# A change to a kernel

A Trainium2 kernel in raw Bass. Each change is traced through the code before it is run; then its result is given, and at the end why.

## The inputs

From the reference program:

~~~python
D_MODEL = 1024
BATCH = 1
SEQ = 2048
DEPTH = 1
DEC_BATCH = 8
DEC_SEQ = 8
PAST_LEN = 4096
PAGE_SIZE = 128
HEAD_DIM = 64
ATTN_WIDTH = D_MODEL // 2
N_HEADS = ATTN_WIDTH // HEAD_DIM
N_KV_HEADS = 2
Q_PER_KV = N_HEADS // N_KV_HEADS
KV_WIDTH = N_KV_HEADS * HEAD_DIM
N_IDX_HEADS = 4
IDX_DIM = 64
TOPK_MAX = 256
Q_BLOCK = 128
ROPE_THETA = 10000.0
SSM_WIDTH = D_MODEL - ATTN_WIDTH
SSM_GROUP = 16
N_SSM_GROUPS = SSM_WIDTH // SSM_GROUP
SSM_STATE = 64
DT_MIN = 1e-3
DT_MAX = 1e-1
D_FF = 4 * D_MODEL
RMS_EPS = 1e-6
NEG = -1e30
OFF_Q = 0
OFF_K = OFF_Q + ATTN_WIDTH
OFF_V = OFF_K + KV_WIDTH
OFF_QI = OFF_V + KV_WIDTH
OFF_KI = OFF_QI + N_IDX_HEADS * IDX_DIM
OFF_WI = OFF_KI + IDX_DIM
OFF_U = OFF_WI + N_IDX_HEADS
IN_WIDTH = OFF_U + SSM_WIDTH
kernel_name = 'hymba_dsa_s5_decoder_step'
~~~

The reference program's inputs, by name, type and shape:

~~~text
x_prompt: float32 [1, 2048, 1024]
x_sample: float32 [8, 8, 1024]
cache_k: float32 [1, 320, 128, 2, 64]
cache_v: float32 [1, 320, 128, 2, 64]
cache_kidx: float32 [1, 320, 128, 64]
state_ssm_re: float32 [1, 8, 32, 64]
state_ssm_im: float32 [1, 8, 32, 64]
page_table: int32 [8, 32]
norm_mix_pre: float32 [1, 1024]
w_in: float32 [1, 1024, 1604]
lambda_re: float32 [1, 32, 64]
lambda_im: float32 [1, 32, 64]
log_dt: float32 [1, 32]
b_re: float32 [1, 32, 64, 16]
b_im: float32 [1, 32, 64, 16]
c_re: float32 [1, 32, 16, 64]
c_im: float32 [1, 32, 16, 64]
d_skip: float32 [1, 512]
w_glu: float32 [1, 512, 512]
b_glu: float32 [1, 512]
w_out: float32 [1, 1024, 1024]
norm_mix_post: float32 [1, 1024]
norm_ffn_pre: float32 [1, 1024]
w_up: float32 [1, 1024, 4096]
w_down: float32 [1, 4096, 1024]
norm_ffn_post: float32 [1, 1024]
~~~

## The kernel

This version passes the check below. Parts that the changes do not touch are left out, as marked.

~~~python
from contextlib import ExitStack
import numpy as np
import concourse.bass as bass
from concourse import mybir
from concourse.alu_op_type import AluOpType as ALU
ACT = mybir.ActivationFunctionType
AX = mybir.AxisListType
F32 = mybir.dt.float32
F32R = mybir.dt.float32r
I32 = mybir.dt.int32
BF16 = mybir.dt.bfloat16
I8 = mybir.dt.int8
P = 128
D = 1024
KD = D // P
SEQ = 2048
NPT = SEQ // P
NT = NPT + 1
NTOK = NT * P
DECB, DECT = 8, 8
NS = DECB * DECT
PAST = 4096
PAGE = 128
NPAGE = PAST // PAGE
HD = 64
# ... lines 26 to 31 left out
GP = G // 2
CH = 8
# ... lines 34 to 36 left out
DFF = 4096
# ... lines 38 to 41 left out
DT, MAG, TH, K1, K2, RS, RC, SIN, COS, AR, AI, DEN, CR, CI, X, Y_, W_, R8, PR, PI_, NAI = range(21)
# ... lines 43 to 53 left out
def project_inputs(nc, A, ident, out_ok, stored, par):
    with ExitStack() as ctx:
        sb = lambda n, s, d=F32: ctx.enter_context(nc.sbuf_tensor(n + "_sb1", s, d))
        sem = lambda n: ctx.enter_context(nc.semaphore(n))
# ... lines 58 to 101 left out
        with nc.Block() as block:
# ... lines 103 to 166 left out
            def _(act):
# ... lines 168 to 189 left out
                def keep_transposes(t):
# ... lines 191 to 198 left out
                    if t == NT - 1:
                        act.activation(q_s[:], pt[0][:], ACT.Copy).then_inc(te_ok, 1)
                        act.activation(k_s[:], pt[1][:, 0, :], ACT.Copy).then_inc(te_ok, 1)
                for k in range(KD):
                    act.wait_ge(w_scaled, k + 1)
                    act.activation(w_hi[:, k, :], w_raw[:, k % 2, :], ACT.Copy).then_inc(w_hi_ok, 1)
                    if k == 1:
                        square_and_high(0)
                for t in range(NT):
# ... lines 208 to 215 left out
                    elif t == 6:
                        act.wait_ge(angles_ok, 1)
                        act.activation(par.S(MAG), par.S(X), ACT.Exp).then_inc(trig_ok, 1)
# ... lines 219 to 222 left out
            def _(dve):
                def low_part(t):
                    dve.wait_ge(xhi_ok, t + 1)
                    dve.tensor_tensor(xT_lo[:, t % 2], xT[:, t % 2], xT_hi[:, t % 2].bitcast(F32),
                                      ALU.subtract).then_inc(xlo_ok, 1)
# ... lines 228 to 232 left out
                def turned_low(t):
# ... lines 234 to 237 left out
                    dve.tensor_tensor(ql[:, s], pt[0][:], qh[:, s].bitcast(F32), ALU.subtract).then_inc(turned_lo, 1)
                    dve.wait_ge(te_ok, 4 * t + 4)
                    dve.tensor_tensor(kl[:, s], pt[1][:, 0, :], kh[:, s].bitcast(F32), ALU.subtract).then_inc(turned_lo, 1)
# ... lines 241 to 281 left out
                for k in range(KD):
# ... lines 283 to 286 left out
                    dve.tensor_tensor(w_lo[:, k, :], w_raw[:, k % 2, :], w_hi[:, k, :].bitcast(F32),
                                      ALU.subtract).then_inc(w_lo_ok, 1)
# ... lines 289 to 390 left out
        self.eng, self.sem, self.n = eng, sem, 0
# ... lines 392 to 408 left out
class Parameters:
    NAMES = ("lam_re", "lam_im", "log_dt", "b_re", "b_im", "c_re", "c_im", "d_skip")
    AT = (0, 5 * (NT - 4), 9 * (NT - 4), 9 * (NT - 4) + 28, 186, DECB * NPAGE)
    def __init__(self, nc, A, ctx, room):
        sb = lambda n, s, d=F32: room.enter_context(nc.sbuf_tensor(n + "_par", s, d))
# ... lines 414 to 416 left out
        self.ld, self.pages_ld, self.keys_sp, self.keys_pool, self.z_pool, *self.kic_ld = (
            ctx.enter_context(nc.semaphore(n)) for n in ("par_ld", "pages_ld", "keys_sp", "keys_pool", "z_pool", "kic_ld0", "kic_ld1", "kic_ld2"))
# ... lines 419 to 431 left out
def state_space(nc, A, ident, fin_st, par):
    NSC = 2 * DECB
    CT, AT = (P, P, NSC), (0, P, 2 * P)
    NALL = 2 * P + NSC
    HG = GP // 2
    BT_END, W0_END, KT_END, Y = 32, 48, 56, 72
    with ExitStack() as ctx:
        sb = lambda n, s, d=F32: ctx.enter_context(nc.sbuf_tensor(n + "_sb2", s, d))
        sem = lambda n: ctx.enter_context(nc.semaphore(n))
        br, bi, cr, ci, dsk = (par.tile[n] for n in ("b_re", "b_im", "c_re", "c_im", "d_skip"))
        T = sb("T", [P, 2, GP, P])
# ... lines 443 to 450 left out
        MT = sb("MT", [P, G, CH * GC])
# ... lines 452 to 454 left out
        H = sb("H", [P, 2, GP, NALL])
# ... lines 456 to 458 left out
        U = [z.rearrange("p (j c) -> p j c", j=CH) for z in (flat(MT[:]), flat(H[:, 1])[:, 0:4096], mix[:, 4096:8192])]
# ... lines 460 to 477 left out
        with nc.Block() as block:
# ... lines 479 to 483 left out
            def _(sp):
                for t, n in enumerate(CT):
                    sp.dma_start(U[t][0:n], A["u_d"][AT[t] * CH:(AT[t] + n) * CH, :].rearrange("(n j) c -> n j c", j=CH)).then_inc(u_ld[t], 16)
# ... lines 487 to 492 left out
                for k, name in ((0, "h0_re"), (1, "h0_im")):
                    sp.dma_start(H[:, k, :, 2 * P:NALL], A[name]).then_inc(h0_ld, 16)
# ... lines 495 to 524 left out
            def _(act):
# ... lines 526 to 532 left out
                for t, n in enumerate(CT):
                    act.wait_ge(u_ld[t], 16)
                    act.activation(Ur[t][0:n].rearrange("p (g j c) -> p j g c", g=G, c=GC), U[t][0:n].rearrange("p j (g c) -> p j g c", c=GC),
                                   ACT.Copy).then_inc(ur_ok, 1)
# ... lines 537 to 650 left out
            def _(pe):
                filled = [0]
                def bank():
                    i = filled[0]
                    filled[0] += 1
                    if i >= 8:
                        pe.wait_ge(bank_free, i - 7)
                    return ps[i % 8]
# ... lines 659 to 706 left out
def blend(nc, A, ident, par):
    NG, NU, KQ = 4, DFF // P, 2
    ND = NU // KQ
    RING = 3
# ... lines 711 to 738 left out
    KC = 512
    PPC, NC, NK, NPAIR = KC // PAGE, PAST // KC, PAST + DECT, DECB // 2
# ... lines 741 to 751 left out
    def feed_units(g):
        T = nt(g)
        out = [(("W", g, 0, i), 5.4) for i in range(T)]
        at = [(2 * i, ("W", g, 1, i), 0.0) for i in range(T)] + [(2 * i + 12, ("N", g, i), 0.0) for i in range(T)]
        at += [(2 * i + 3 + k, ("M", g, i, k), 0.0) for i in range(T) for k in range(9)]
        out += [(u, c) for _, u, c in sorted(at, key=lambda x: (x[0], x[1][0] != "W", x[1][2]))]
        for j in range(NU):
            out += [(("U", g, j), 5.4)]
            if j % 2 and j >= 3:
# ... lines 761 to 766 stand in the diff
        out, a, b, i = [], 0.0, 0.0, 0
        for u, c in main:
            out.append(u)
# ... lines 770 to 790 left out
    before = {u: None for u in feed}
    before.update(zip(queued[1:], queued))
    splits_at = {u: [] for u in feed}
    feats_at = {u: [] for u in feed}
    for g in range(NG):
# ... lines 796 to 798 left out
        else:
            at = [("D", g - 1, ND - 2, 2), ("D", g - 1, ND - 2, 3), ("D", g - 1, ND - 1, 0), ("D", g - 1, ND - 1, 1)]
# ... lines 801 to 846 left out
    bank_no, freed_by, n_free = {}, [], {"act": 0, "dve": 0}
    def fill(key, engine):
        bank_no[key] = len(freed_by)
        n_free[engine] += 1
        freed_by.append((engine, n_free[engine]))
    tiles_of = lambda g: range(nt(g))
# ... lines 853 to 858 stand in the diff
            fill(u, "act")
        elif u[0] == "N":
# ... lines 861 to 867 stand in the diff
        elif u[0] == "D":
            for h, i in down_banks(u[1])[2 * u[3]:2 * u[3] + 2]:
                key = ("D", u[1], u[2], h, i)
                sum_by[key] = "act" if h or beside_search(u) else "dve"
                fill(key, sum_by[key])
                if u[2] and sum_by[key] == "act":
# ... lines 874 to 884 stand in the diff
    steps = {"M": {0: sq_no, 5: sq_no, 1: mean_no, 6: mean_no, 2: root_no, 7: root_no, 3: rs_no, 8: rs_no},
             "E": {0: sq_no, 1: mean_no, 2: root_no, 3: rs_no}}
# ... lines 887 to 893 left out
    turn_s = {t: n for n, t in enumerate(t for ts in SELECT for t in ts)}
# ... lines 895 to 929 left out
    with ExitStack() as ctx:
# ... lines 931 to 938 left out
        ctx.enter_context(nc.sbuf_tensor("arena", [P, (SIDE + MAIN + 2048 + 64) // 4], F32))
        at = [base]
        def place_at(n, s, d=F32, size=-1):
            t = nc.alloc_sbuf_tensor_at(n + "_b", s, d, offset=at[0])
            n = size if size >= 0 else int(np.prod(s[1:])) * (2 if d == BF16 else 4)
            at[0] += n + -n % 32
            return t
        X = [place_at(f"x_{n}", [P, KD, 512], F32R) for n in ("hi", "lo")]
        H = place_at("h", [P, 8 * 512], F32R)
        DN = place_at("dn", [P, 8 * 512], F32R)
        UP = place_at("up", [P, 4 * D], F32R)
        raw = place_at("raw", [P, 4, D])
        acc4 = place_at("acc", [P, 4, D])
        hr = place_at("hr", [P, 2, 512])
# ... lines 953 to 959 left out
        at[0] = side
# ... lines 961 to 967 left out
        end_s = at[0]
        at[0] = side
# ... lines 970 to 976 left out
        nmx = place_at("nmx", [P, 2])
        rsum = place_at("rsum", [P, 2, NH])
# ... lines 979 to 986 stand in the diff
        assert max(end_s, end_a, at[0]) <= base + SIDE + MAIN + 2048, (end_s - base, end_a - base, at[0] - base)
        SLOTS = 9
        assert base <= par.kic_at
        kic, at[0] = par.kic, par.kic_at + 3 * DECB * KC * 4
        rl = place_at("rl", [P, 4, KC])
        sjunk_a, sjunk = place_at("sjunk_a", [NS, CUT], BF16), place_at("sjunk", [NS, NK], BF16)
        assert at[0] <= base + 8 * KB * SLOTS
        at[0] = base
        kv = place_at("kv", [P, SLOTS, 2, PPC, 2, P])
        after_kv, at[0] = at[0], base + 8 * KB
        zb, sob, wglu = place_at("zb", [P, 2, 4, CH, 64]), place_at("sob", [P, 2, 4, 64, CH]), place_at("wglu", [P, 4, 512])
        gate, bglu = place_at("gate", [P, 2, 512]), place_at("bglu", [P, 4])
        assert at[0] <= base + 56 * KB
        at[0] = after_kv
# ... lines 1001 to 1008 left out
        wcol, sel, wsel = place_at("wcol", [P, 2]), place_at("sel", [P, 2, NS]), place_at("wsel", [P, 2, NS])
        newmask = place_at("newmask", [NS, DECT])
        spt = place_at("spt", [1, DECB * NPAGE], I32)
        q16, qz = place_at("q16", [P, 4, P]), place_at("qz", [P, DECB, NKV, QPK, DECT])
        rep32, rep = place_at("rep32", [NS, DECB, NS]), place_at("rep", [NS, DECB, NS], BF16)
# ... lines 1014 to 1016 left out
        assert at[0] <= base + MAIN, at[0] - base
        acc = lambda i: acc4[:, i, :] if i < 4 else accs[:]
        up = lambda c: (UP[:, (c % 2) * D:(c % 2) * D + D], UP[:, (2 + c % 2) * D:(3 + c % 2) * D])
        def dn(m, c):
            z = UP if m == ND - 1 else DN
# ... lines 1022 to 1028 stand in the diff
                return FS[:, 0], FS[:, 1]
            z = (DN if i < 2 else H)[:].rearrange("p (i x k q) -> p i x k q", i=2, x=2, q=P)
            return z[:, i % 2, 0], z[:, i % 2, 1]
# ... lines 1032 to 1035 left out
        junk = hr[:].rearrange("p a n -> p (a n)")
        def split_of(x):
            if x[0] == "wo":
                return X[0][:, x[3]], X[1][:, x[3]]
            return up(x[2]) if x[0] == "u" else dn(x[2] // 2, x[2] % 2)
        def split_after(x):
            kind, g = x[0], x[1]
            if kind == "wo":
                if x[2]:
                    return full_at(("W", g, 0, nt(g) - 1))
# ... lines 1046 to 1051 stand in the diff
        sem = lambda n: ctx.enter_context(nc.semaphore(n + "_b"))
        pst = lambda n, s: ctx.enter_context(nc.psum_tensor(n, s, F32))
        ring = [pst(f"r{i}", [P, 512]) for i in range(RING)]
        sc = [pst(f"sc{i}", [P, 512]) for i in range(2)]
        tr = [pst(f"tr{i}", [P, 512]) for i in range(2)]
        po = pst("po", [P, NH, HD])
        sring = [*sc, *tr]
        raw_ld, wo_ld = [sem(f"raw_ld{i}_") for i in range(4)], [sem(f"wo_ld{i}_") for i in range(8)]
# ... lines 1060 to 1066 stand in the diff
        x2_st, y_st = [sem(f"x2_st{i}_") for i in range(5)], [sem(f"y_st{i}_") for i in range(5)]
        qi_ld, mask_st = [sem("qi_ld0_"), sem("qi_ld1_")], [sem("mask_st0_"), sem("mask_st1_")]
        s_full, s_free, comb_ok, causal_ok, trial_ok, count_ok, mask_ok, own = (
# ... lines 1070 to 1084 left out
        def summed(eng, key):
            if sum_by[key] == "dve":
                eng.wait_ge(free_dve, freed_by[bank_no[key]][1])
            elif key[2] == 0:
                eng.wait_ge(free_act, freed_by[bank_no[key]][1])
            else:
                eng.wait_ge(add_pool, add_no[key])
# ... lines 1092 to 1124 left out
        with nc.Block() as block:
            @block.sync
            def _(sp):
                def load(x):
                    wait(sp, lo_ok, behind_of[x])
                    kind, g = x[0], x[1]
# ... lines 1131 to 1133 left out
                    else:
                        if x[2] == 3 and kind == "u":
                            sp.wait_ge(xn_ok, last_tile(g))
                        sp.dma_start(raw_of(x), A["w_up" if kind == "u" else "w_down"][x[2]]).then_inc(raw_ld[slot_of[x]], 16)
# ... lines 1138 to 1145 left out
                def load_x(g, i):
                    t = tile0(g) + i
                    if i == 0:
                        wait(sp, add_pool, adds_of[g - 1] if g else 0)
# ... lines 1150 to 1154 left out
                def feed_part(u):
                    kind, g = u[0], u[1] if len(u) > 1 else 0
# ... lines 1157 to 1176 left out
                    if kind == "M" and u[3] == 5:
                        t = tile0(g) + u[2]
                        sp.wait_ge(res_ok, t + 1)
                        sp.dma_start(x2_d[t], acc(u[2])).then_inc(x2_st[u[2]], 16)
# ... lines 1181 to 1185 left out
                    if kind == "E" and is_last(u):
                        sp.wait_ge(ring_full, all_down(g, ND - 1))
                        for i in tiles_of(g):
                            dst = UP[:, i * D:(i + 1) * D].bitcast(F32) if i < 4 else xs[:]
                            if i == 4:
                                sp.wait_ge(res_ok, last_tile(g))
                            sp.dma_start(dst, x2_d[tile0(g) + i]).then_inc(x2_ld, 16)
                    if kind == "E" and u[3] == 4:
# ... lines 1194 to 1196 left out
                        dst, src = (A["y_p"][t * P:(t + 1) * P, :], acc(i)) if t < NPT else (A["y_s"], acc(i)[0:NS, :])
                        sp.dma_start(dst, src).then_inc(y_st[i], 16)
# ... lines 1199 to 1265 left out
                for dst, name in ((q16, "q_s_d"), (rep32, "rep")):
                    sp.dma_start(dst[:], A[name]).then_inc(ss_ld, 16)
# ... lines 1268 to 1289 left out
                for u in plan:
# ... lines 1291 to 1324 left out
                    elif u[0] == "Z":
                        for i in range(5):
                            sp.wait_ge(y_st[i], 16 * (NG if i < 4 else 1))
# ... lines 1328 to 1330 left out
            def _(pe):
                def bank(key):
                    n = bank_no[key]
                    if n >= RING:
                        engine, v = freed_by[n - RING]
                        pe.wait_ge(free[engine], v)
                    return ring[n % RING]
                def project_out(g, h, i):
# ... lines 1339 to 1342 left out
                    for k in range(KD):
                        if i == 0:
                            pe.wait_ge(lo_ok, split_no["wo", g, h, k])
                        for n, (f, w) in enumerate(((fh, X[0]), (fh, X[1]), (fl, X[0]))):
                            mm = pe.matmul(x[:], f[:, k], w[:, k], start=k == n == 0, stop=(k, n) == (KD - 1, 2))
                    mm.then_inc(ring_full, 1)
                def turn_x(g, i):
                    pe.wait_ge(xn_ok, tile0(g) + i + 1)
                    for b in range(2):
                        x = bank(("N", g, i, b))
                        for a in range(4):
                            mm = pe.transpose(x[:, a * P:(a + 1) * P], acc(i)[:, (4 * b + a) * P:(4 * b + a + 1) * P], ident[:])
                        mm.then_inc(ring_full, 1)
                def go_up(g, j):
                    if j == 0:
# ... lines 1358 to 1382 stand in the diff
                def index(s, p, k):
                    ts = SELECT[s]
                    if p >= len(ts) or k % piece_step(p) or k // piece_step(p) >= len(pieces(ts[p])):
# ... lines 1386 to 1390 left out
                    rows = slice(HD * (h % 2), HD * (h % 2) + HD)
# ... lines 1392 to 1487 left out
                def sample_values(r, c):
                    if c <= NC:
# ... lines 1490 to 1494 left out
                        for k in range(PPC if c < NC else 1):
                            at_ = c * KC + k * P
# ... lines 1497 to 1526 left out
                def sample_part(u):
# ... lines 1528 to 1540 left out
                    elif u[0] == "SO" and u[2] == 1:
                        pe.wait_ge(so2_ok, 8 * (u[1] + 1))
                        pe.transpose(ring[0][:, 0:P], o2[:].rearrange("p k d -> p (k d)"), ident[:]).then_inc(st_full, 1)
                for u in plan:
# ... lines 1545 to 1556 left out
                    elif u[0] == "N":
                        turn_x(*u[1:])
                    elif u[0] == "U":
# ... lines 1560 to 1565 stand in the diff
                    s = slot_of[x]
                    act.wait_ge((wo_ld if x[0] == "wo" else raw_ld)[s], 16 * turn_of[x])
                    wait(act, ring_full, split_after(x))
                    if x[0] == "u" and x[2] < 2 and x[1]:
                        act.wait_ge(y_ok, tile0(x[1]))
                    act.activation(split_of(x)[0], raw_of(x), ACT.Copy).then_inc(hi_ok, 1)
                def feature(g, i):
                    wait(act, ring_full, all_down(g - 1, ND - 2 if i < 2 else ND - 1) if g else 0)
                    n = feat_no[g, i]
                    for k in range(2):
                        act.wait_ge(f_ld[k], 16 * (n // 2 + 1))
                        act.activation(feat(i)[0][:, 4 * k:4 * k + 4], f_in[:, k], ACT.Copy).then_inc(f_hi, 1)
                def square_sum(u):
                    x = norm_of(u)
                    wait(act, ss_ok, sq_no[x] - 1)
                    act.activation(junk, acc(u[2]), ACT.Square, accum_out=ssum[:, col_of[x]:col_of[x] + 1]).then_inc(ss_ok, 1)
# ... lines 1582 to 1586 left out
                def behind(u):
                    if u is None:
                        return
                    kind = u[0]
                    if kind == "W":
                        g, h, i = u[1:]
                        act.wait_ge(ring_full, full_at(u))
                        wait(act, y_st[i], 16 * g if i < 4 else 0)
                        act.activation(acc(i)[:, 512 * h:512 * h + 512], ring[bank_no[u] % RING][:], ACT.Copy).then_inc(free_act, 1)
                    elif kind == "N":
                        g, i = u[1:]
# ... lines 1598 to 1612 stand in the diff
                            key = ("D", g, m, h, i)
                            if sum_by[key] != "act":
                                continue
                            act.wait_ge(ring_full, full_at(key))
                            if m == 0:
                                dst = acc(i)[:, 512 * h:512 * h + 512]
                            else:
# ... lines 1620 to 1635 stand in the diff
                    for x in splits_at[u]:
                        split(x)
                    behind_late(before[u])
                    for f in feats_at[u]:
                        feature(*f)
                    if kind == "M" and u[3] == 0:
                        act.wait_ge(free_act, freed_by[bank_no["W", g, 1, u[2]]][1])
                        wait(act, h_lo_ok, hid_done(g - 1, NU - 1) if g else 0)
                        square_sum(u)
                    elif kind == "M" and u[3] == 5:
                        act.wait_ge(res_ok, tile0(g) + u[2] + 1)
                        square_sum(u)
                    elif kind == "E" and u[3] == 0:
                        act.wait_ge(h_lo_ok, hid_done(g, NU - 1))
# ... lines 1650 to 1655 stand in the diff
                def count_upper(t, i):
                    n = turn_s[t]
                    if i == 0:
# ... lines 1659 to 1662 left out
                def select_part(s, p, k):
# ... lines 1664 to 1666 left out
                    if p < len(ts) and k % piece_step(p) == 0 and k // piece_step(p) < len(pieces(ts[p])):
# ... lines 1668 to 1671 left out
                        for b in range(2 * u, min(2 * u + 2, banks(t))):
                            i, w = index_bank[t, h, b], part_w(width(t), 512, b)
                            act.wait_ge(s_full, i + 1)
                            act.activation(relu[:, r % 2, 512 * (b - 2 * u):512 * (b - 2 * u) + w], sring[i % SRING][:, 0:w],
                                           ACT.Relu).then_inc(s_free, 1)
                def keep_output(t):
# ... lines 1678 to 1680 left out
                    act.activation(aT[:, t % 2], tr[n % 2][:].rearrange("p (f q) -> p f q", q=P), ACT.Copy).then_inc(tr_free, 1)
                def keep_prob(t, h, b):
# ... lines 1683 to 1686 left out
                    act.activation(pT[:, j % 3, 0:m, :], tr[i % 2][:, 0:m * P].rearrange("p (k q) -> p k q", q=P),
                                   ACT.Copy).then_inc(tr_free, 1)
# ... lines 1689 to 1700 left out
                def sample_part(u):
                    if u[0] == "SQ":
                        act.wait_ge(sc_ready, 1)
                        act.activation(qiS[:].rearrange("p b h t -> p h b t"),
                                       ring[2][:, 0:NIH * NS].rearrange("p (h b t) -> p h b t", h=NIH, t=DECT), ACT.Copy).then_inc(qiS_ok, 1)
                    elif u[0] == "SI" and u[1] <= NC:
# ... lines 1707 to 1710 left out
                        for k in range(2):
                            act.activation(rl[:, (2 * c + k) % 4, 0:m], ring[k][:, 0:m], ACT.Relu).then_inc(rl_ok, 1)
# ... lines 1713 to 1716 left out
                    elif u[0] == "GL":
# ... lines 1718 to 1720 left out
                        act.activation(gate[:, k % 2, 0:m], ring[k % 2][:, 0:m], ACT.Sigmoid, bias=bglu[:, k % 4:k % 4 + 1]).then_inc(gate_ok, 1)
# ... lines 1722 to 1724 left out
                    elif u[0] == "SV" and 0 <= u[2] - 1 <= NC:
# ... lines 1726 to 1729 left out
                        if c < NC:
                            act.activation(pTs[:, n % 3], ring[n % 2][:].rearrange("p (k q) -> p k q", q=P), ACT.Copy).then_inc(st_free, 1)
                        else:
                            act.activation(pTs[0:DECT, n % 3, 0, :], ring[n % 2][0:DECT, 0:P], ACT.Copy).then_inc(st_free, 1)
                    elif u[0] == "SO" and u[2] == 2:
                        r = u[1]
                        act.wait_ge(st_full, (NC + 2) * (r + 1))
                        for par in range(2):
                            for b in range(2):
                                rows, tok = slice(HD * par, HD * par + HD), (2 * r + b) * DECT
                                src = ring[0][rows, b * 64:b * 64 + 64].rearrange("p (f a t) -> p f a t", a=2, t=DECT)[:, :, par, :]
                                act.activation(aTs[rows, :, tok:tok + DECT], src, ACT.Copy).then_inc(aTs_ok, 1)
# ... lines 1742 to 1749 left out
                    elif u[0] != "AB":
                        feed_part(u)
            @block.gpsimd
# ... lines 1753 to 1769 stand in the diff
                        key = ("D", g, m, h, i)
                        if sum_by[key] != "act" or m == 0:
                            continue
                        pool.wait_ge(free_act, freed_by[bank_no[key]][1])
                        summed(pool, ("D", g, m - 1, h, i))
                        dst = acc(i)[:, 512 * h:512 * h + 512]
                        pool.tensor_tensor(dst, dst, part[:, add_no[key] % 2, :], ALU.add).then_inc(add_pool, 1)
                def feed_part(u):
                    kind, g = u[0], u[1] if len(u) > 1 else 0
                    old = before[u]
                    if old and old[0] == "U":
# ... lines 1781 to 1784 left out
                    if kind == "M" and u[3] == 4:
                        i = u[2]
                        t = tile0(g) + i
                        pool.wait_ge(mixn_ok, t + 1)
                        pool.wait_ge(x_ld[i % 2], 16 * (2 * g + i // 2 + 1))
# ... lines 1790 to 1797 stand in the diff
                        pool.wait_ge(x2_ld, 16 * last_tile(g))
                        pool.wait_ge(yn_ok, t + 1)
                        z = UP[:, i * D:(i + 1) * D].bitcast(F32) if i < 4 else xs[:]
                        pool.tensor_tensor(acc(i), acc(i), z, ALU.add).then_inc(y_ok, 1)
                def causal(z, t, ok):
                    d = z[:, t * P:(t + 1) * P]
                    pool.affine_select(out=d, in_=d, compare_op=ALU.is_ge, fill=NEG, base=0, pattern=[[-1, P]],
# ... lines 1805 to 1811 left out
                def sample_part(u):
# ... lines 1813 to 1821 left out
                    if u == ("SI", NC):
# ... lines 1823 to 1827 left out
                        for n in range(NKV):
                            rows = slice(HD * n, HD * n + HD)
                            pool.tensor_copy(qz[rows, :, n], q16[rows, :, 0:NS].rearrange("p a (b t) -> p b a t", t=DECT)).then_inc(sprep, 1)
# ... lines 1831 to 1845 left out
            def _(dve):
                c = Count(dve, own)
                def split(x):
                    dve.wait_ge(hi_ok, split_no[x])
                    hi, lo = split_of(x)
                    dve.tensor_tensor(lo, raw_of(x), hi.bitcast(F32), ALU.subtract).then_inc(lo_ok, 1)
                def feature(g, i):
                    n = feat_no[g, i]
                    hi, lo = feat(i)
                    for k in range(2):
                        dve.wait_ge(f_hi, n + k + 1)
                        dve.tensor_tensor(lo[:, 4 * k:4 * k + 4], f_in[:, k], hi[:, 4 * k:4 * k + 4].bitcast(F32),
                                          ALU.subtract).then_inc(f_lo, 1)
                def behind(u):
                    if u is None:
                        return
                    if u[0] == "N":
                        g, i = u[1:]
# ... lines 1864 to 1872 stand in the diff
                        for h, i in down_banks(g)[2 * r:2 * r + 2]:
                            key = ("D", g, m, h, i)
                            if sum_by[key] != "dve":
                                continue
                            dve.wait_ge(ring_full, full_at(key))
                            dst, x = acc(i)[:, 512 * h:512 * h + 512], ring[bank_no[key] % RING]
                            if m == 0:
                                dve.tensor_copy(dst, x[:]).then_inc(free_dve, 1)
# ... lines 1881 to 1886 stand in the diff
                    dve.wait_ge(ss_ok, sq_no[x])
                    dve.tensor_scalar(mean[:, z], ssum[:, z], 1.0 / D, EPS, ALU.mult, ALU.add).then_inc(mean_ok, 1)
                def scale(u, weight, done):
                    x, i = norm_of(u), u[2]
                    z = slice(col_of[x], col_of[x] + 1)
                    dve.wait_ge(root_ok, root_no[x])
                    inverse_root(dve, rs[:, z], mean[:, z], root[:, z], newton[:, 0:1], newt, 4 * (rs_no[x] - 1)).then_inc(rs_ok, 1)
                    dve.wait_ge(rs_ok, rs_no[x])
                    dve.scalar_tensor_tensor(out=acc(i), in0=acc(i), scalar=rs[:, z], in1=weight, op0=ALU.mult, op1=ALU.mult).then_inc(done, 1)
                def feed_part(u):
# ... lines 1897 to 1903 stand in the diff
                        mean_square(u)
                    elif kind == "M" and u[3] == 3:
                        dve.wait_ge(gb_ld, 16 * (2 * g + 1))
                        scale(u, gbuf[:], mixn_ok)
                    elif kind == "M" and u[3] == 8:
# ... lines 1909 to 1911 left out
                    elif kind == "E" and u[3] == 3:
# ... lines 1913 to 2072 left out
                def sample_part(u):
# ... lines 2074 to 2077 left out
                    elif u[0] == "SI" and 0 <= u[1] - 1 <= NC:
                        w = u[1] - 1
                        m = KC if w < NC else DECT
                        at_ = ((w % 2) * NC // 2 + w // 2) * KC if w < NC else PAST
                        dve.wait_ge(wt_full, w + 1)
                        if w < NC:
                            dve.tensor_copy(smask[:, at_:at_ + m], ring[2][0:NS, 0:m]).then_inc(wt_ok, 1)
                        else:
                            dve.tensor_tensor(smask[:, at_:at_ + m], ring[2][0:NS, 0:m], newmask[:], ALU.add).then_inc(wt_ok, 1)
# ... lines 2087 to 2102 left out
                    elif u[0] == "SO" and u[2] == 0:
# ... lines 2104 to 2107 left out
                        for k in range(4):
                            rows, n = slice(32 * k, 32 * k + 32), k % 2
                            for z in range(2):
                                dve.tensor_scalar(o2[rows, z, :], ring[2][rows, HD * n:HD * n + HD], srinv[rows, :], None, ALU.mult).then_inc(so2_ok, 1)
# ... lines 2112 to 2122 left out
def hybrid_layer(nc, A):
# ... lines 2124 to 2140 left out
    with ExitStack() as ctx:
        ident = ctx.enter_context(nc.sbuf_tensor("ident_sb", [P, P], F32))
        ident_ld, stored, fin_st, *out_ok = (ctx.enter_context(nc.semaphore(n)) for n in ("ident_ld", "stored", "fin_st", "out_ok0", "out_ok1"))
        with nc.Block() as block:
            @block.sync
            def _(sp):
                sp.dma_start(ident[:], A["ident"]).then_inc(ident_ld, 16)
# ... lines 2148 to 2214 left out
~~~

## The check

Each version is built for the chip and then run in the instruction-level simulator with its race detector on. The run must end, and the outputs must be finite and agree with the reference within bounds. A version can fail by a data race, a semaphore race, a deadlock, NaN or inf, wrong values, a read of memory that it has not written, or a refusal by the build. The simulator fills memory that was never written with NaN and refuses most reads of bytes that still belong to an earlier tile.

## Change 1, to the kernel above

~~~diff
--- before.py
+++ after.py
@@ -761,6 +761,7 @@
                 out += [(("D", g, j // 2 - 1, q), 2.7) for q in range(T)]
         at = [(2 * q, ("D", g, ND - 1, q), 2.7) for q in range(T)]
         at += [(min(2 * i + 3, 2 * T - 1) + k if k < 4 else max(2 * i + 7, 2 * T + i), ("E", g, i, k), 0.0) for i in range(T) for k in range(5)]
+        at += [(2 * T - 1, ("F", g, T - 1), 0.0)] * (g == NG - 1)
         return out + [(u, c) for _, u, c in sorted(at, key=lambda x: (x[0], x[1][0] != "D", x[1][2]))]
     def merge(main, side):
         whole, share = sum(c for _, c in main), sum(c for _, c in side) * 1.04
@@ -853,6 +854,7 @@
     down_banks = lambda g: [(h, i) for i in tiles_of(g) for h in range(2)]
     beside_search = lambda u: any(v[0] == "S" for v in plan[max(place[u] - 4, 0):place[u] + 5])
     sum_by, add_no, n_add, adds_of = {}, {}, 0, {}
+    both = lambda u: u[1] == NG - 1 and u[2] % 2
     hid_no, n_hid = {}, 0
     for u in feed:
         if u[0] == "W":
@@ -861,7 +863,9 @@
             for b in range(2):
                 fill((*u, b), "dve")
         elif u[0] == "U":
-            for b in range(1 + (u[1] == NG - 1)):
+            if both(u):
+                fill((*u, "pair"), "dve")
+            for b in range(1 + both(u)):
                 fill((*u, b), "act")
                 n_hid += 1
                 hid_no[*u, b] = n_hid
@@ -874,11 +878,14 @@
                     n_add += 1
                 add_no[key] = n_add
             adds_of[u[1]] = n_add
+        elif u[0] == "F":
+            for h in range(2):
+                fill((*u, h), "act")
     full_at = lambda key: bank_no[key] + 1
-    nb = lambda g: 1 + (g == NG - 1)
-    all_up = lambda g, j: full_at(("U", g, j, nb(g) - 1))
+    nb = lambda u: 1 + both(u)
+    all_up = lambda g, j: full_at(("U", g, j, int(both(("U", g, j)))))
     all_down = lambda g, m: full_at(("D", g, m, 1, nt(g) - 1))
-    hid_done = lambda g, j: hid_no["U", g, j, nb(g) - 1]
+    hid_done = lambda g, j: hid_no["U", g, j, int(both(("U", g, j)))]
     tile0 = lambda g: 4 * g
     last_tile = lambda g: tile0(g) + nt(g)
     sq_no, mean_no, root_no, rs_no, col_of = {}, {}, {}, {}, {}
@@ -979,8 +986,9 @@
         rinv = place_at("rinv", [P, NH])
         end_a = at[0]
         at[0] = side
-        XS = [place_at(f"xs_{n}", [P, KD, NS], F32R) for n in ("hi", "lo")]
-        HS = place_at("hs", [P, 8, P], F32R)
+        XS, HS = place_at("xs_both", [P, KD, P], F32R), place_at("hs", [P, 4, P], F32R)
+        xs_part = lambda z: XS[:, :, NS * z:NS * z + NS]
+        pairs, fold = place_at("pairs", [P, 2, P]), place_at("fold", [P, NS])
         FS = place_at("fs", [P, 2, KD, P], F32R)
         hrs = place_at("hrs", [P, 2, NS])
         accs = place_at("accs", [P, D])
@@ -1022,7 +1030,9 @@
             return z[:, c * D:(c + 1) * D], z[:, (2 + c) * D:(3 + c) * D]
         def hid(j, b):
             s = 2 * (j // 2 % 2) + j % 2
-            z = H[:].rearrange("p (a t) -> p a t", t=512) if b == 0 else HS[:]
+            if b:
+                return HS[:, s - 1:s + 1, 0:NS], HS[:, s - 1:s + 1, NS:P]
+            z = H[:].rearrange("p (a t) -> p a t", t=512)
             return z[:, s], z[:, 4 + s]
         def feat(i):
             if i == 4:
@@ -1046,6 +1056,8 @@
                 return all_up(g - 1, NU - 1) if g else 0
             c = x[2]
             if kind == "u":
+                if g == NG - 1 and c >= 2 and c % 2 == 0:
+                    return full_at(("U", g, c - 1, "pair"))
                 return all_up(g, c - 2) if c >= 2 else all_down(g - 1, ND - 1) if g else 0
             m = c // 2
             return full_at(("W", g, 1, nt(g) - 1)) if m == 0 else all_up(g, NU - 1) if m == ND - 1 else all_down(g, m - 1)
@@ -1060,7 +1072,7 @@
         hi_ok, lo_ok, ring_full, free_act, free_dve = (sem(x) for x in ("hi_ok", "lo_ok", "ring_full", "free_act", "free_dve"))
         free = {"act": free_act, "dve": free_dve}
         f_ld, f_hi, f_lo = [sem("f_ld0_"), sem("f_ld1_")], sem("f_hi"), sem("f_lo")
-        sq_ok, h_hi_ok, h_lo_ok, add_pool, pad_ok = (sem(x) for x in ("sq_ok", "h_hi_ok", "h_lo_ok", "add_pool", "pad_ok"))
+        sq_ok, h_hi_ok, h_lo_ok, add_pool, fold_ok = (sem(x) for x in ("sq_ok", "h_hi_ok", "h_lo_ok", "add_pool", "fold_ok"))
         ss_ok, mean_ok, root_ok, rs_ok, newt = (sem(x) for x in ("ss_ok", "mean_ok", "root_ok", "rs_ok", "newt"))
         mixn_ok, res_ok, xn_ok, x_hi_ok, yn_ok, y_ok = (sem(x) for x in ("mixn_ok", "res_ok", "xn_ok", "x_hi_ok", "yn_ok", "y_ok"))
         x_ld, gp_ld, gb_ld, x2_ld = [sem("x_ld0_"), sem("x_ld1_")], sem("gp_ld"), sem("gb_ld"), sem("x2_ld")
@@ -1358,25 +1370,46 @@
                         pe.wait_ge(free_dve, freed_by[bank_no["N", g, nt(g) - 1, 1]][1])
                     pe.wait_ge(lo_ok, split_no["u", g, j])
                     hi, lo = up(j)
-                    for b in range(nb(g)):
-                        w, xx = (512, X) if b == 0 else (NS, XS)
-                        x = bank(("U", g, j, b))
+                    if both(("U", g, j)):
+                        x = bank(("U", g, j, "pair"))[:, 0:2 * P].rearrange("p (c q) -> p c q", c=2)
+                        w = UP[:].rearrange("p (z c k q) -> p z c k q", z=2, c=2, q=P)
                         for k in range(KD):
-                            c = slice(k * P, (k + 1) * P)
-                            for n, (wt, y) in enumerate(((hi, xx[0]), (hi, xx[1]), (lo, xx[0]))):
-                                mm = pe.matmul(x[:, 0:w], wt[:, c], y[:, k], start=k == n == 0, stop=(k, n) == (KD - 1, 2))
+                            for z in range(2):
+                                mm = pe.matmul(x, XS[:, k], w[:, z, :, k], start=k == z == 0, stop=k == KD - 1 and z == 1)
                         mm.then_inc(ring_full, 1)
+                    x = bank(("U", g, j, 0))
+                    for k in range(KD):
+                        c = slice(k * P, (k + 1) * P)
+                        for n, (wt, y) in enumerate(((hi, X[0]), (hi, X[1]), (lo, X[0]))):
+                            mm = pe.matmul(x[:], wt[:, c], y[:, k], start=k == n == 0, stop=(k, n) == (KD - 1, 2))
+                    mm.then_inc(ring_full, 1)
+                    if both(("U", g, j)):
+                        if j == 1:
+                            pe.wait_ge(fold_ok, 1)
+                        pe.wait_ge(free_dve, freed_by[bank_no["U", g, j, "pair"]][1])
+                        x = bank(("U", g, j, 1))
+                        for c in range(2):
+                            mm = pe.matmul(x[:, c * NS:(c + 1) * NS], pairs[:, c], fold[:], start=True, stop=True)
+                        mm.then_inc(ring_full, 1)
+                def fold_down(g, i):
+                    for h in range(2):
+                        summed(pe, ("D", g, ND - 1, h, i))
+                        x = bank(("F", g, i, h))
+                        pe.matmul(x[0:NS, :], fold[:], acc(i)[:, 512 * h:512 * h + 512], start=True, stop=True).then_inc(ring_full, 1)
                 def go_down(g, m, r):
                     pe.wait_ge(lo_ok, split_no["d", g, 2 * m + 1])
                     pe.wait_ge(h_lo_ok, hid_done(g, 2 * m + 1))
-                    if (g, m, r) == (NG - 1, 0, 0):
-                        pe.wait_ge(pad_ok, 1)
                     for h, i in down_banks(g)[2 * r:2 * r + 2]:
                         x = bank(("D", g, m, h, i))
-                        tok, col = (slice(i * P, (i + 1) * P) if i < 4 else slice(0, P)), slice(512 * h, 512 * h + 512)
+                        tok, col = slice(i * P, (i + 1) * P), slice(512 * h, 512 * h + 512)
                         for c in range(KQ):
-                            a, b = hid(2 * m + c, i // 4)
                             hi, lo = dn(m, c)
+                            if i == 4:
+                                for w in (hi, lo):
+                                    mm = pe.matmul(x[:], HS[:, 2 * (m % 2) + c], w[:, col], start=c == 0 and w is hi,
+                                                   stop=c == KQ - 1 and w is lo)
+                                continue
+                            a, b = hid(2 * m + c, 0)
                             for n, (f, w) in enumerate(((a, hi), (a, lo), (b, hi))):
                                 mm = pe.matmul(x[:], f[:, tok], w[:, col], start=c == n == 0, stop=(c, n) == (KQ - 1, 2))
                         mm.then_inc(ring_full, 1)
@@ -1560,6 +1593,8 @@
                         go_up(*u[1:])
                     elif u[0] == "D":
                         go_down(*u[1:])
+                    elif u[0] == "F":
+                        fold_down(*u[1:])
             @block.scalar
             def _(act):
                 def split(x):
@@ -1598,15 +1633,16 @@
                         for b in range(2):
                             act.wait_ge(ring_full, full_at((*u, b)))
                             x = ring[bank_no[*u, b] % RING][:].rearrange("p (a q) -> p a q", a=4)
-                            dst = X[0][:, 4 * b:4 * b + 4, i * P:(i + 1) * P] if i < 4 else XS[0][:, 4 * b:4 * b + 4, :]
+                            dst = X[0][:, 4 * b:4 * b + 4, i * P:(i + 1) * P] if i < 4 else xs_part(0)[:, 4 * b:4 * b + 4]
                             act.activation(dst, x[:, :, 0:P if i < 4 else NS], ACT.Copy).then_inc(x_hi_ok, 1)
                     elif kind == "U":
                         g, j = u[1:]
-                        for b in range(nb(g)):
+                        for b in range(nb(u)):
                             act.wait_ge(ring_full, full_at((*u, b)))
                             wait(act, h_lo_ok, hid_done(g, j - 2) if j >= 2 else hid_done(g - 1, NU - 1) if g else 0)
-                            s, w = (hr, 512) if b == 0 else (hrs, NS)
-                            act.activation(s[:, j % 2, :], ring[bank_no[*u, b] % RING][:, 0:w], ACT.Relu).then_inc(free_act, 1)
+                            x = ring[bank_no[*u, b] % RING]
+                            s, x = (hr[:, j % 2, :], x[:]) if b == 0 else (hrs[:], x[:, 0:2 * NS].rearrange("p (c t) -> p c t", c=2))
+                            act.activation(s, x, ACT.Relu).then_inc(free_act, 1)
                     elif kind == "D":
                         g, m, r = u[1:]
                         for h, i in down_banks(g)[2 * r:2 * r + 2]:
@@ -1620,16 +1656,21 @@
                                 dst = part[:, add_no[key] % 2, :]
                                 wait(act, add_pool, add_no[key] - 2)
                             act.activation(dst, ring[bank_no[key] % RING][:], ACT.Copy).then_inc(free_act, 1)
+                    elif kind == "F":
+                        for h in range(2):
+                            act.wait_ge(ring_full, full_at((*u, h)))
+                            act.activation(acc(u[2])[0:NS, 512 * h:512 * h + 512], ring[bank_no[*u, h] % RING][0:NS, :],
+                                           ACT.Copy).then_inc(free_act, 1)
                 def behind_late(u):
                     if u is None or u[0] != "U":
                         return
                     g, j = u[1:]
-                    for b in range(nb(g)):
+                    for b in range(nb(u)):
                         act.wait_ge(sq_ok, hid_no[*u, b])
                         m = j // 2
                         wait(act, ring_full, all_down(g, m - 2) if m >= 2 else full_at(("W", g, 1, nt(g) - 1)))
-                        s, w = (hr, 512) if b == 0 else (hrs, NS)
-                        act.activation(hid(j, b)[0][:, 0:w], s[:, j % 2, :], ACT.Copy).then_inc(h_hi_ok, 1)
+                        s = hr[:, j % 2, :] if b == 0 else hrs[:]
+                        act.activation(hid(j, b)[0], s, ACT.Copy).then_inc(h_hi_ok, 1)
                 def feed_part(u):
                     kind, g = u[0], u[1] if len(u) > 1 else 0
                     behind(before[u])
@@ -1650,6 +1691,8 @@
                         for h in range(2):
                             key = ("D", g, ND - 1, h, u[2])
                             summed(act, key)
+                        if u[2] == 4:
+                            act.wait_ge(free_act, freed_by[bank_no["F", g, 4, 1]][1])
                         square_sum(u)
                     elif kind in "ME" and u[3] in (2, 7):
                         square_root(u)
@@ -1753,17 +1796,17 @@
             def _(pool):
                 def square(u):
                     g, j = u[1:]
-                    for b in range(nb(g)):
+                    for b in range(nb(u)):
                         pool.wait_ge(free_act, freed_by[bank_no[*u, b]][1])
-                        s = (hr if b == 0 else hrs)[:, j % 2, :]
+                        s = hr[:, j % 2, :] if b == 0 else hrs[:]
                         pool.tensor_tensor(s, s, s, ALU.mult).then_inc(sq_ok, 1)
                 def low(u):
                     g, j = u[1:]
-                    for b in range(nb(g)):
+                    for b in range(nb(u)):
                         pool.wait_ge(h_hi_ok, hid_no[*u, b])
-                        s, w = (hr, 512) if b == 0 else (hrs, NS)
+                        s = hr[:, j % 2, :] if b == 0 else hrs[:]
                         a, z = hid(j, b)
-                        pool.tensor_tensor(z[:, 0:w], s[:, j % 2, :], a[:, 0:w].bitcast(F32), ALU.subtract).then_inc(h_lo_ok, 1)
+                        pool.tensor_tensor(z, s, a.bitcast(F32), ALU.subtract).then_inc(h_lo_ok, 1)
                 def add(u):
                     g, m, r = u[1:]
                     for h, i in down_banks(g)[2 * r:2 * r + 2]:
@@ -1790,8 +1833,7 @@
                         pool.tensor_tensor(acc(i), acc(i), x_in(i), ALU.add).then_inc(res_ok, 1)
                     if kind == "U" and (g, u[2]) == (NG - 1, 0):
                         pool.wait_ge(xn_ok, last_tile(g))
-                        pool.memset(HS[:].bitcast(F32), 0.0).then_inc(pad_ok, 1)
-                        pool.wait_ge(pad_ok, 1)
+                        pool.tensor_tensor(fold[:], ident[:, 0:NS], ident[:, NS:P], ALU.add).then_inc(fold_ok, 1)
                     if kind == "E" and u[3] == 4:
                         i = u[2]
                         t = tile0(g) + i
@@ -1864,9 +1906,8 @@
                         for b in range(2):
                             dve.wait_ge(x_hi_ok, 2 * (tile0(g) + i) + b + 1)
                             x = ring[bank_no[*u, b] % RING][:].rearrange("p (a q) -> p a q", a=4)
-                            at_, w = (slice(i * P, (i + 1) * P), P) if i < 4 else (slice(0, NS), NS)
-                            hi, lo = X if i < 4 else XS
-                            dve.tensor_tensor(lo[:, 4 * b:4 * b + 4, at_], x[:, :, 0:w], hi[:, 4 * b:4 * b + 4, at_].bitcast(F32),
+                            hi, lo = [z[:, :, i * P:(i + 1) * P] for z in X] if i < 4 else [xs_part(z) for z in range(2)]
+                            dve.tensor_tensor(lo[:, 4 * b:4 * b + 4], x[:, :, 0:P if i < 4 else NS], hi[:, 4 * b:4 * b + 4].bitcast(F32),
                                               ALU.subtract).then_inc(free_dve, 1)
                     elif u[0] == "D":
                         g, m, r = u[1:]
@@ -1881,6 +1922,11 @@
                             else:
                                 summed(dve, ("D", g, m - 1, h, i))
                                 dve.tensor_tensor(dst, x[:], dst, ALU.add).then_inc(free_dve, 1)
+                def copy_pair(u):
+                    key = (*u, "pair")
+                    dve.wait_ge(ring_full, full_at(key))
+                    x = ring[bank_no[key] % RING][:, 0:2 * P].rearrange("p (c q) -> p c q", c=2)
+                    dve.tensor_copy(pairs[:], x).then_inc(free_dve, 1)
                 def mean_square(u):
                     x = norm_of(u)
                     z = slice(col_of[x], col_of[x] + 1)
@@ -1897,7 +1943,11 @@
                     kind, g = u[0], u[1] if len(u) > 1 else 0
                     behind(before[u])
                     for x in splits_at[u]:
+                        if x[0] == "u" and kind == "U" and both(u):
+                            copy_pair(u)
                         split(x)
+                    if kind == "U" and both(u) and not any(x[0] == "u" for x in splits_at[u]):
+                        copy_pair(u)
                     for f in feats_at[u]:
                         feature(*f)
                     if kind in "ME" and u[3] in (1, 6):
~~~

### Trace

1. The hunks, in order.
- `feed_units`: a unit ("F", g, T-1) is added at key 2T-1 for the last group.
- Bank plan: `both`, a "pair" bank freed by dve, block b=1 only for odd j, two F banks freed by act; `nb`, `all_up`, `hid_done` follow.
- SBUF: XS becomes [P,8,128], HS [P,4,128]; `pairs` and `fold` are new; `hid` returns half-column slices.
- `split_after`: even c≥2 in the last group waits for the pair of c-1.
- Semaphores: pad_ok goes, fold_ok comes.
- PE: pair matmul, fold matmul, `fold_down`, packed `go_down`, F dispatch.
- Act: XS halves, `hrs` for two chunks, F copy-back, a free_act wait in E(4,0).
- Pool: square and low on the new slices; memset replaced by the fold add.
- DVE: XS low half, `copy_pair`, its placement around `split`.

2. Space. Old XS was 2·8·64·4 = 4096 bytes, new is 8·128·4 = 4096. HS goes from 4096 to 2048. `pairs` adds 1024 and `fold` 256. The net is 768 bytes less, so the region assertion is not threatened.

3. Pair arithmetic. `up(c)` puts hi at (c%2)·D and lo at (2+c%2)·D; the view "p (z c k q)" gives z=0 hi, z=1 lo, with c the parity. `XS[:, k]` is 128 columns, hi tokens then lo tokens, both written as F32R by act and DVE through `xs_part`. Output is 128 rows by 256 fp32, 1 KiB in one bank. Only k=z=0 has start. The fold matmul contracts 128 rows of `pairs[:, c]` with `fold`, whose row t and row t+64 both select token t, giving [q, 64] per c. Does the second start=True in that bank destroy the first result? The Trainium skill's PSUM page says the start clears bits, not data, and neither result accumulates further. Closed.

4. Who writes `fold` before PE reads it? Pool adds the two halves of `ident` at unit U(3,0) and increments fold_ok; PE waits `fold_ok` ≥ 1 at j=1. Later reads follow on the same queue. The later F matmul is covered too. The removed pad_ok memset filled HS beyond 64 columns; now low fills columns 64 to 127 and high fills 0 to 63, for both slots s-1 and s. With j=1, s=1, slots 0:2; j=3, s=3, slots 2:4. `go_down` reads 2·(m%2)+c after `hid_done(g, 2m+1)`, the b=1 count. Every byte is written.

5. Ring order at U(3,1). Fills are pair n, block 0 at n+1, block 1 at n+2; PE takes them in that order. Block 1 needs n-1 freed, which belongs to the previous unit and is freed by `behind(before[u])`. PE then waits for the DVE copy of the pair. Could DVE be stuck in `split` first? `copy_pair(u)` is called before a u split there, and itself waits only for the pair matmul. The exact placement in `splits_at` is left out, but the pair-first order serves both c=j+1 and c=j+2. Reuse of `pairs` at j=3: the copy waits for the pair matmul of j=3, issued after the fold matmul of j=1; matmuls complete in program order by the skill's TensorE page. Closed.

6. UP reuse. The split of even c overwrites parity 0, last read by the pair of c-1, which `split_after` names. Odd c waits `all_up(g, c-2)`, block 1 of c-2, issued after that pair. `hrs` single-buffered: relu of j waits h_lo_ok for j-2. Closed.

7. Down. For i=4, c=0 with hi starts, c=1 with lo stops; rows 0–63 hold the hi part, 64–127 the lo part. `fold_down` sums them after `summed` for m=ND-1. Act then writes `acc(4)[0:NS]` after ring_full. The values are right if the units come in the right order.

8. Where does F land in the feed? For g=3, T=nt(3)=5, since i=4 exists there. D units sit at 2q: 0, 2, 4, 6, 8. For E(4,0): min(2·4+3, 2·5-1)+0 = min(11, 9) = 9. For F: 2T-1 = 9. The sort key is `(x[0], x[1][0] != "D", x[1][2])`. E(4,0) is ("E", 3, 4, 0), key (9, True, 4). F is ("F", 3, 4), key (9, True, 4). The keys are equal. Python's `sorted` is stable, and `at` receives the E list one line before F. Thus E(4,0) precedes F. `merge` does `for u, c in main: out.append(u)`, which keeps main order; no printed line reorders it.

9. What does act do at E(4,0)? After `behind(before[u])` it waits h_lo_ok, then both `summed` keys, then `if u[2] == 4: act.wait_ge(free_act, freed_by[bank_no["F", g, 4, 1]][1])`. That value is the ordinal of the second F fill among all act fills. Its increments come from act's own `kind == "F"` branch in `behind`, called as `behind(before[u])` for a unit later than F. Could other increments reach the count first? The F fills come after every W, U and D fill in the feed (the last D is at 8, F at 9), so they are the last two act fills. Each earlier act fill has just one increment, so free_act can reach at most the target minus 2 before the F copies are issued.

10. Does another engine supply them? free_act is incremented only in act's bank copies. PE may reach F and run `fold_down`, since `summed` is met, but act never passes its wait to issue the copies. The wait precedes its own increments on one in-order queue. The composition of `queued` is left out, yet no choice of it lets act copy out F before reaching F in the plan.

11. Remaining: the F unit in the other engines' `feed_part` meets guards on `kind == "E"` or `kind in "ME"` in the printed lines, so no index u[3] is taken on it. The left-out sync lines cannot be judged.

12. Weighing. The pair, fold and packed-hidden paths hold in data and ordering. The one fault is the tie at key 9: E(4,0) goes before F, and act waits there for two free_act increments that it would itself issue later. It depends on no timing and is met on every schedule, before the last output is stored. A deadlock is the forecast.

Verdict before the run: it deadlocks (chance of passing: 4 in 100).

### Result

The version deadlocked.

~~~text
DeadlockException: Deadlock detected!
simulate(): machine quiescent with 7 timeline(s) still parked — deadlock:
  Core 0: ACT waits for an instruction of its own.
  Core 0: ACT is stuck at I-32989 (EventSemaphore, just before kernel.py:1616): free_act_b (Sem172) is 597 and must be >= 599. ACT I-32996 (Activation, kernel.py:1662) would add 1, but comes 4 instructions after this wait, on the same engine; 1 more instruction would add to it.
  Core 0: PL is stuck at I-36354 (TensorTensor, kernel.py:1843): yn_ok_b (Sem192) is 15 and must be >= 16. DVE I-42927 (TensorScalarPtr, kernel.py:1941) would add 1, but comes 7 instructions after I-42914, where DVE is stuck; 1 more instruction would add to it.
  Core 0: DVE is stuck at I-42914 (TensorScalarPtr, kernel.py:1934): ss_ok_b (Sem183) is 50 and must be >= 51. ACT I-32990 (Activation, kernel.py:1616) would add 1, but comes 1 instruction after I-32989, where ACT is stuck.
  Core 0: SP is stuck at I-11296 (DMACopy, kernel.py:1210): y_ok_b (Sem193) is 15 and must be >= 16. PL I-36354 (TensorTensor, kernel.py:1843) would add 1, but PL is stuck at it; 1 more instruction would add to it.
  Core 0: PE is stuck at I-42949 (EventSemaphore, just after kernel.py:1398): barrier_Pool_Activation_PE_DVE_SP_release (Sem97) is 0 and must be >= 1. PL I-42956 (EventSemaphore) would add 4, but comes 6 instructions after I-36354, where PL is stuck.
~~~

## Trying a fix

Steps 8 and 9 found this fault. ACT's stop at `free_act_b` 597 of 599 is the `E(4,0)` wait. The two missing increments, from line 1662, are its own F copies. The added F entry at key `2 * T - 1` sets this off; F needs an earlier key.

~~~diff
--- before.py
+++ after.py
@@ -762,5 +762,5 @@
         at = [(2 * q, ("D", g, ND - 1, q), 2.7) for q in range(T)]
         at += [(min(2 * i + 3, 2 * T - 1) + k if k < 4 else max(2 * i + 7, 2 * T + i), ("E", g, i, k), 0.0) for i in range(T) for k in range(5)]
-        at += [(2 * T - 1, ("F", g, T - 1), 0.0)] * (g == NG - 1)
+        at += [(2 * T - 2, ("F", g, T - 1), 0.0)] * (g == NG - 1)
         return out + [(u, c) for _, u, c in sorted(at, key=lambda x: (x[0], x[1][0] != "D", x[1][2]))]
     def merge(main, side):
~~~

With T = 5 the F unit gets key 8. The last D has key 8 too but sorts first, and E(4,0) keeps key 9. F now stands ahead of E(4,0), so ACT should issue both F copies before its wait. F's banks stay the last two fills, so 599 still fits. The left-out sync lines and a value or race fault hidden behind the deadlock are the remaining risks. Chance of passing: 80 in 100.

The patched version passed the check.

The pass confirms that the new key removes the deadlock and that no second fault shows in the simulator; the patched version was not run on a chip. The patch cures the order and keeps ACT's wait and the whole change. "F needs an earlier key" is too strong: appending F before the E list at the equal key 9 would also put it ahead of `E(4,0)`.

## Why change 1 failed

An engine cannot pass a wait that only its own later instructions satisfy. The rule comes from the code and the message. Before the change, `E(4,0)` had no wait on F copies in ACT's queue; its `summed` waits were for D units, whose last key, 8, is below its own 9. A chip would hang too (not run there): the Trainium skill's hang guide lists unsatisfiable semaphore waits as a cause, and ScalarE's queue is strict FIFO.

The trace in hindsight. Steps 8 and 9 decided it and hold: the equal keys with a stable sort, then the unmeetable wait. Step 10's claim that PE can get through `fold_down` agrees with PE waiting at the closing barrier.

Step 5 left the exact placement in `splits_at` open, step 10 the composition of `queued`, and step 11 the sync lines. The patched version differs from the failing one only in F's key, and its pass shows that none of these fails the simulator check. It also supports what the trace closed on the pair, fold and packed-hidden paths there, though it settles nothing about the chip.

To carry over. When a new unit is placed in a sorted plan and another unit waits in the same engine's queue for its result, compute both full sort keys for every tile that has such a wait, ties and append order included, and confirm the producer comes first.
